# A change to a kernel

A Trainium2 kernel in Tile. Each change is traced through the code before it is run; then its result is given, and at the end why.

## The inputs

From the reference program:

~~~python
D_MODEL = 2048
BATCH = 1
SEQ = 1024
DEPTH = 1
DEC_BATCH = 1
DEC_SEQ = 512
PAST_LEN = 128
N_MEM = 256
DIL_PAIRS = ((128, 1), (512, 4), (2048, 16))
N_DIL = 3
A_HEADS = 4
A_HD = 128
A_WIDTH = A_HEADS * A_HD
B_HEADS = 8
Q_LORA = 512
KV_LORA = 512
D_NOPE = 128
D_ROPE = 64
D_V = 128
B_WIDTH = B_HEADS * D_V
ROPE_BASE = 10000.0
Q_BLOCK = 128
C_HEADS = 4
C_HD = 128
C_WIDTH = C_HEADS * C_HD
D_MIX = A_WIDTH + B_WIDTH + C_WIDTH
N_BUCKETS = 32
MAX_DISTANCE = 1024
EPS = 1e-6
NEG = -1e30
IN_SIZES = (N_DIL * A_WIDTH, A_WIDTH, A_WIDTH, A_WIDTH,
            Q_LORA, KV_LORA, D_ROPE, B_WIDTH,
            C_WIDTH, C_WIDTH)
D_IN = sum(IN_SIZES)
kernel_name = 'hybrid_dilated_mla_memory_encoder'
_drawn_inputs = setup_inputs
def setup_inputs(seed: int = 0) -> dict:
    key = jax.random.key(seed)
    ks = jax.random.split(key, 16)
    def w(k, shape, fan_in):
        return jax.random.normal(k, shape, jnp.float32) * (fan_in ** -0.5)
    def gain(k, dim):
        return 1.0 + 0.01 * jax.random.normal(k, (DEPTH, dim), jnp.float32)
    return {
        'x_prompt': jax.random.normal(ks[0], (BATCH, SEQ, D_MODEL), jnp.float32),
        'x_sample': jax.random.normal(ks[1], (DEC_BATCH, DEC_SEQ, D_MODEL), jnp.float32),
        'mem_prompt': jax.random.normal(ks[2], (BATCH, N_MEM, D_MODEL), jnp.float32),
        'mem_sample': jax.random.normal(ks[3], (DEC_BATCH, N_MEM, D_MODEL), jnp.float32),
        'pre_gain': gain(ks[4], D_MODEL),
        'w_in': w(ks[5], (DEPTH, D_MODEL, D_IN), D_MODEL),
        'q_gain': gain(ks[6], Q_LORA),
        'w_uq': w(ks[7], (DEPTH, Q_LORA, B_HEADS * (D_NOPE + D_ROPE)), Q_LORA),
        'kv_gain': gain(ks[8], KV_LORA),
        'w_ukv': w(ks[9], (DEPTH, KV_LORA, B_HEADS * (D_NOPE + D_V)), KV_LORA),
        'mem_gain': gain(ks[10], D_MODEL),
        'w_mem_kv': w(ks[11], (DEPTH, D_MODEL, 2 * C_WIDTH), D_MODEL),
        'w_out': w(ks[12], (DEPTH, D_MIX, D_MODEL), D_MIX),
        'post_gain': gain(ks[13], D_MODEL),
        'rel_bias': 0.5 * jax.random.normal(ks[14], (N_BUCKETS, N_DIL * A_HEADS), jnp.float32),
    }
def setup_inputs(seed=0):
    import zlib
    import numpy as np
    out = dict(_drawn_inputs(seed))
    spreads = {}
    factors = {'pre_gain': 4.446, 'q_gain': 8.0, 'kv_gain': 8.0, 'mem_gain': 8.0, 'post_gain': 7.833}
    for name, (base, spread) in spreads.items():
        noise = np.random.default_rng([zlib.crc32(name.encode()), seed]).standard_normal(out[name].shape)
        drawn = base * np.exp(spread * noise) if base else spread * noise
        out[name] = __import__('jax').numpy.asarray(drawn.astype(out[name].dtype))
    for name, factor in factors.items():
        out[name] = (out[name] * factor).astype(out[name].dtype)
    return out
~~~

## The kernel

This version passes the check below. Parts that the changes do not touch are left out, as marked.

~~~python
from contextlib import ExitStack
import numpy as np
import concourse.bass as bass
import concourse.tile as tile
from concourse import mybir
from concourse.masks import make_identity
from concourse._compat import with_exitstack
F32 = mybir.dt.float32
F32R = mybir.dt.float32r
AF = mybir.ActivationFunctionType
ALU = mybir.AluOpType
AX = mybir.AxisListType
IN_ORDER = {mybir.EngineType.PE, mybir.EngineType.Activation, mybir.EngineType.DVE, mybir.EngineType.Pool,
            mybir.EngineType.SP}
PSUM = bass.MemoryType.PSUM
DRAM = bass.MemoryType.DRAM
P = 128
D = 2048
NC_D = D // P
T_P, T_S = 1024, 512
NT = T_P + T_S
# ... lines 22 to 50 left out
class Timeline:
    def __init__(self):
        self.at = {}
    def put(self, step, fn, *args):
        self.at.setdefault(step, []).append((fn, args))
    def run(self, step):
        for fn, args in self.at.pop(step, []):
            fn(*args)
@with_exitstack
def hybrid_layer(ctx: ExitStack, tc: tile.TileContext, x_prompt, x_sample, mem_prompt, mem_sample,
# ... lines 61 to 63 left out
    w_in, w_uq, w_ukv, w_mem_kv, w_out = (w[0] for w in (w_in, w_uq, w_ukv, w_mem_kv, w_out))
    x_rows = lambda t: (x_prompt[0, t:t + P, :] if t < T_P else x_sample[0, t - T_P:t - T_P + P, :])
    y_rows = lambda t: (y_prompt[0, t:t + P, :] if t < T_P else y_sample[0, t - T_P:t - T_P + P, :])
    consts = ctx.enter_context(tc.tile_pool(name="consts", bufs=1))
    dram = ctx.enter_context(tc.tile_pool(name="scratch", bufs=1, space=DRAM))
    def pool(**kw):
        return tc.tile_pool(reuse_waits="tile", **kw)
    def scratch(name, shape):
        return dram.tile(list(shape), F32, name=name)
    qaT = [scratch(f"qaT{i}", (P, NT)) for i in range(12)]
    kaT = [scratch(f"kaT{i}", (P, NT)) for i in range(4)]
    agT = [scratch(f"agT{i}", (P, NT)) for i in range(4)]
    cT = {k: scratch(f"c{k}T", (512, NT)) for k in ("q", "kv")}
    krT = scratch("krT", (64, NT))
    ksT = scratch("ksT", (P, NT))
    bgT = [scratch(f"bgT{i}", (P, NT)) for i in range(8)]
    xqT = [scratch(f"xqT{i}", (2 * P, NT)) for i in range(4)]
    xgT = [scratch(f"xgT{i}", (P, NT)) for i in range(4)]
    va = scratch("va", (NT, 512))
    mkT = [scratch(f"mkT{i}", (2 * P, 2 * N_MEM)) for i in range(4)]
    mv = scratch("mv", (2, 2 * N_MEM, 512))
    qnT = [scratch(f"qnT{i}", (P, NT)) for i in range(8)]
    qrT = [scratch(f"qrT{i}", (P, NT)) for i in range(4)]
    knT = [scratch(f"knT{i}", (P, NT)) for i in range(8)]
    vb = [scratch(f"vb{i}", (NT, 256)) for i in range(4)]
# ... lines 89 to 94 stand in the diff
    make_identity(nc, ident)
    eps = consts.tile([P, 1], F32, name="eps")
    nc.vector.memset(eps, EPS)
    warm = consts.tile([P, 1], F32, name="warm")
    nc.scalar.activation(warm, eps, AF.Copy, scale=2.0)
    def gain_columns(name, g, n):
# ... lines 101 to 103 left out
    def f(ap):
        return ap.bitcast(F32)
# ... lines 106 to 108 left out
    ps_m = low.enter_context(pool(name="ps_m", bufs=6, space=PSUM))
    ps_t = low.enter_context(pool(name="ps_t", bufs=2, space=PSUM))
    tail = ExitStack()
    sp = tail.enter_context(pool(name="sp", bufs=4, side="right"))
    with ExitStack() as ph:
        ap = {}
        for names in (("A11", "A12"), ("S3", "S2")):
            ap.update(dict.fromkeys(names, ph.enter_context(pool(name="operands" + names[0], bufs=1))))
        rp = ph.enter_context(pool(name="ring", bufs=7))
        ap.update(dict.fromkeys(("A22", "S1", "S4"), ph.enter_context(pool(name="operands", bufs=1))))
        op = ph.enter_context(pool(name="weights", bufs=5))
        ep = ph.enter_context(pool(name="small", bufs=1))
        LEAD = 4
        steps, before, after = [], Timeline(), Timeline()
        def ring(name, *shape):
            return rp.tile([P] + list(shape), F32, tag="ring", name=name)
# ... lines 125 to 129 left out
            return sp.tile([P, 512], F32, tag="st", name="st")
        def store_parts(out, st, i):
            H = ep.tile([P, 512], F32R, tag="junk" + "vs"[i % 2], name="H")
# ... lines 133 to 136 left out
        def split_weights(shape, src, scale=1.0, engine=nc.vector):
            H = op.tile([P] + shape, F32R, tag="H", name="wH")
            L = op.tile([P] + shape, F32R, tag="L", name="wL")
# ... lines 140 to 146 left out
        def row_squares(x, parts, ss):
            for i, k, engine in parts:
                junk = ep.tile([P, 512], F32, tag="junk" + engine, name="junk")
# ... lines 150 to 164 left out
        OPS = ("A11", "A12", "S3", "S2", "A22", "S1", "S4")
        MI = 13
        MP = (4,30)
# ... lines 168 to 176 left out
        def mem_weights(col, k, c0=0, c1=4):
# ... lines 178 to 205 left out
            def prep():
                engine = nc.gpsimd if MP[0] <= c + col // 32 < MP[1] else nc.vector
                mem["op"].append(split_weights([512], mem["w", col, c // 4][:, c % 4, :], engine=engine))
            def run():
                if c == 0:
                    mem["acc"] = [product_bank() for _ in range(4)]
                wH, wL = mem["op"].pop(0)
                hH, hL = (t[:, c % 4, :] for t in mem["h", c // 4])
                for j, a in enumerate(mem["acc"]):
                    s = slice(P * j, P * j + P)
                    for i, (w, h) in enumerate(((wH, hH), (wH, hL), (wL, hH))):
                        lhsT, rhs = (w[:, s], h) if col == 0 else (h[:, s], w)
                        nc.tensor.matmul(a, lhsT=lhsT, rhs=rhs, start=(c == 0 and i == 0),
                                         stop=(c == NC_D - 1 and i == 2))
# ... lines 220 to 251 left out
        for col in (0, 512):
            for c in range(NC_D):
                steps.append(mem_step(col, c))
        X, R, A, ss, rc, rows = {}, {}, {}, {}, {}, {}
# ... lines 256 to 270 left out
            rows[b, t] = as_rows(rc[b, t], 2, stage() if b else ep.tile([P, 512], F32, tag="T3", name="rr", bufs=2))
# ... lines 272 to 291 left out
            return ap["A22"].tile([P, 8, 256], F32, tag=tag, name="h") if tag else place_ring(n)
        def place_ring(n):
            return ring("h", 8, 256)
        SUMS = {"S3": ("A11", "A21", -1), "S1": ("A21", "A22", 1), "S2": ("A22", "S3", -1), "S4": ("A12", "S2", -1)}
# ... lines 296 to 313 left out
        def pair(b, col, dest, finish, scale=1.0):
# ... lines 315 to 318 left out
            def load(k):
                B[k] = ring("w", 8, 256)
                nc.sync.dma_start(B[k], w_in[1024 * k:1024 * k + 1024, col:col + 256].rearrange("(c p) n -> p c n", p=P))
# ... lines 322 to 336 left out
                        T3[i] = ep.tile([P, 4, P], F32, tag="T3", name="T3", bufs=2)
# ... lines 338 to 340 left out
            def t3(i):
                T3[i] = ep.tile([P, 4, P], F32, tag="T3", name="T3", bufs=2)
                nc.gpsimd.tensor_sub(T3[i], block(1, 1, i), block(0, 1, i))
            def t1(i):
                nc.gpsimd.tensor_sub(block(0, 0, i), block(0, 1, i), block(0, 0, i))
            def t2(i):
                nc.gpsimd.tensor_sub(block(0, 1, i), block(1, 1, i), block(0, 0, i))
            def t4(i):
                nc.gpsimd.tensor_sub(block(1, 0, i), block(0, 1, i), block(1, 0, i))
            def prep(j, i):
                if b and j < 2:
                    src = B["first"][:, 8 * j + 4 * i:8 * j + 4 * i + 4, :]
                elif j == 2:
                    src = T3[i]
                else:
                    src = block(*((0, 0), (1, 0), None, (0, 1), (1, 0), (0, 0), (1, 1))[j], i)
                parts[j, i] = split_weights([4, P], src, scale)
            def run(j, i):
                if i == 0:
                    M[j] = product_bank()[:, :256]
                wH, wL = parts.pop((j, i))
                hH, hL = A[b, OPS[j]]
                for c in range(4):
                    for x, (w, h) in enumerate(((wH, hH), (wH, hL), (wL, hH))):
                        nc.tensor.matmul(M[j], lhsT=w[:, c, :], rhs=h[:, 4 * i + c, :], start=(i == c == x == 0),
                                         stop=(i == 1 and c == 3 and x == 2))
# ... lines 367 to 406 left out
            def finish(n, st):
                c = slice(512 * b, 512 * b + 512)
                if kind == "parts":
                    return store_parts((out[n][:P, c], out[n][P:, c]), st, n)
                if kind == "silu":
                    nc.scalar.activation(st, st, AF.Silu)
                nc.sync.dma_start(out[n][:, c], st)
# ... lines 414 to 425 left out
            def finish(n, st):
                got[n] = st
                if n:
                    for i in range(2):
                        before.put(now[0] + 2 + i, turn, i)
            return finish
        now = [0]
        def key_rope(b):
            t0 = len(steps)
            K, parts = {}, {}
            def load():
                K["w"] = ring("rw", NC_D, 64)
                nc.sync.dma_start(K["w"], w_in[:, C_KR:C_KR + 64].rearrange("(c p) n -> p c n", p=P))
            def change():
                nc.vector.tensor_sub(K["w"][:, 8:, :], K["w"][:, 8:, :], K["w"][:, :8, :])
            def prep(j, i):
                W = op.tile([P, 4, P], F32R, tag="H", name="rW")
                c = (0, 8, 8)[j] + 4 * i
                src = K["w"][:, c:c + 4, :]
                nc.scalar.copy(W[:, :, :64], src)
                nc.vector.tensor_sub(W[:, :, 64:], src, f(W[:, :, :64]))
                parts[j, i] = W
            def run(j, i):
# ... lines 449 to 451 left out
                for t, n in (((0, "A11"), (1, "S1")), ((0, "A12"),), ((1, "A22"),))[j]:
                    a = K["acc"][:, 256 * t:256 * t + 256]
                    hH, hL = A[b, n]
                    for c in range(4):
# ... lines 456 to 458 left out
                        nc.tensor.matmul(a[:64], lhsT=W[:, c, :64], rhs=hL[:, 4 * i + c, :], start=False, stop=last,
                                         skip_group_check=True)
            def leave():
                low, st = stage()[:64], stage()[:64]
                nc.scalar.copy(low, K["acc"][64:])
                nc.vector.tensor_add(st, K["acc"][:64], low)
                nc.sync.dma_start(krT[:, 512 * b:512 * b + 512], st)
# ... lines 466 to 471 left out
        CR, SQ = {}, {}
        def low_rank(b, kind, u):
# ... lines 474 to 477 left out
            def finish(n, st):
                low_rank_square(kind, st, u == n == 0)
                if u == n == 1:
                    before.put(now[0] + 4, low_rank_sums, kind)
                    before.put(now[0] + 8, low_rank_norm, b, kind)
            return dest, finish
        def low_rank_square(kind, s, first):
# ... lines 485 to 487 left out
            else:
                s2 = ep.tile([P, 512], F32, tag="junks", name="s2")
# ... lines 490 to 496 left out
            SQ[kind] = ep.tile([P, 4, 2], F32, tag="col", name="col", bufs=2)
            nc.scalar.activation(SQ[kind], pc[:, :8].rearrange("p (a b) -> p a b", b=2), AF.Sqrt, bias=eps, scale=1.0 / 512)
            nc.vector.reciprocal(SQ[kind], SQ[kind])
        def low_rank_norm(b, kind):
# ... lines 501 to 503 left out
            raw = CR[kind]
# ... lines 505 to 524 left out
        def hankel(g, off, parts, w):
            u = u_rows[g]
            return bass.AP(tensor=u.tensor, offset=u.offset + off, ap=[[1, parts], [U_LEN, 4], [1, w]])
        kinds = ((0, P, 256), (1, P, 256), (2, 64, P), (2, 32, P))
        def bias_load(k):
            g, blk, w = kinds[k]
            t = ring("hk", 2, 4, 256)
# ... lines 532 to 538 left out
                    q0 = P - blk - blk * i
                    nc.sync.dma_start(hk[q0:q0 + blk, :, blk * i:blk * i + blk], hankel(2, 192 - blk, blk, blk))
        def bias_turn(k, h):
            w = kinds[k][2]
            pb = turn_bank()
            nc.tensor.matmul(pb[:, :w], lhsT=BT["fl"], rhs=BT[k][:, 0, h, :w], start=True, stop=True)
# ... lines 545 to 550 stand in the diff
        def quarters(b, at, place, kept):
            for t in range(2):
                load, squares, inverse, turn, pace = at[t]
                for k in range(2):
                    before.put(load, x_load, b, t, k)
                    for i in range(2):
                        before.put(squares + pace * (2 * k + i) // 4, x_squares, b, t, k, i)
                before.put(inverse, x_inverse, b, t)
                before.put(turn - (2 if kept else 1), x_spread, b, t)
                for k in range(2):
                    for c in range(0, 8, 2):
                        before.put(turn + pace * (8 * k + c) // 8, x_turn, b, t, k, c, place)
                    if kept:
                        before.put(turn + pace * (k + 1), h_store, b, QUARTERS[t][k], QUARTERS[t][k])
        def operands(b, t0, splits):
# ... lines 566 to 568 left out
        def sums(b, t0, at, places, pace):
            for n in at:
                for i in range(2):
                    before.put(t0 + at[n] + pace * i, combine, b, n, places[n], i, nc.vector)
        quarters(0, ((8, 10, 12, 15, 2), (10, 13, 15, 18, 2)), place_first, False)
# ... lines 574 to 576 left out
        for b in range(3):
# ... lines 578 to 587 left out
            for u in range(2):
                pair(b, C_XQ + 256 * u, plain, store(xqT[2 * u:2 * u + 2], b, "parts"), A_SCALE)
# ... lines 590 to 599 left out
            end = len(steps)
            if b == 0:
                s = start + 6 + 14 * 5
                before.put(s, bias_fetch)
                for g in range(3):
                    before.put(s + 7 + 2 * g, bias_rows, g)
                for k in range(4):
# ... lines 607 to 612 stand in the diff
                HL, HC, HS, pace = ((6,7,8,20),(12,16,20,26),(16,20,24,30),2)
                for n, at in zip(("A11", "A21", "A22", "A12"), HL):
                    before.put(s + at, h_load, b + 1, n)
                places = {"S3": "A11", "S1": "A21", "S2": "A22", "S4": "A12"}
                sums(b + 1, s, dict(zip(places, HC)), places, pace)
                for n, at in zip(places, HS):
                    before.put(s + at, h_store, b + 1, n, places[n])
                for n, at in AL.items():
                    before.put(end - 14 + at, h_load, b + 1, n)
                operands(b + 1, end - 14, AT)
        n_steps, ready = len(steps), 0
        with tc.manual_schedule(engines=IN_ORDER):
            for t in range(-LEAD, n_steps):
                now[0] = t
                before.run(t)
                while ready < min(n_steps, t + (2 if t < 20 else LEAD) + 1):
                    steps[ready][0]()
                    ready += 1
                if t >= 0:
                    steps[t][1]()
                after.run(t)
        now[0] = n_steps
        last_leave = lambda rest=before, at=n_steps: rest.run(at)
    with ExitStack() as ph:
        lp = ph.enter_context(pool(name="lp", bufs=3))
# ... lines 638 to 641 left out
        def bank():
            return ps.tile([P, 512], F32, tag="acc", name="acc")
# ... lines 644 to 646 left out
        def fetch_c(kind, s):
            CN[kind, s] = []
            for c in range(0, 4, 2):
                raw = lp.tile([P, 2, 512], F32, tag="craw", name="craw", bufs=2)
# ... lines 651 to 653 left out
        def split_c(kind, s, engine):
            H, L = halves(cp.tile([P, 2, 4, 512], F32R, tag="c", name="c"))
# ... lines 656 to 660 left out
        W, RAW = {}, {}
        def fetch(key, src):
            raw = lp.tile([P, 4, P], F32, tag="sraw", name="sraw")
# ... lines 664 to 669 left out
        def split_w(key):
            H = lp.tile([P, 4, P], F32R, tag="sH", name="sH", bufs=2)
            L = lp.tile([P, 4, P], F32R, tag="sL", name="sL", bufs=2)
# ... lines 673 to 675 left out
        def up_block(kind, key, s, out, scale):
            wH, wL = W[key]
            H, L = CN[kind, s]
# ... lines 679 to 690 left out
            def leave():
                if key[0] == "qr":
                    return leave_rotated()
                st = sp.tile([P, 512], F32, tag="st", name="lst", bufs=2)
                if scale is None:
                    nc.vector.tensor_copy(st, a)
                else:
                    nc.vector.tensor_scalar(st, a, scale, None, op0=ALU.mult)
                nc.sync.dma_start(out[:, 512 * s:512 * s + 512], st)
# ... lines 700 to 707 left out
            st = sp.tile([P, 512], F32, tag="st", name="qrst", bufs=2)
# ... lines 709 to 752 left out
            def leave():
                st = sp.tile([P, 2, 256], F32, tag="st", name="lstv", bufs=2)
                nc.vector.tensor_copy(st, a.rearrange("p (a b) -> p a b", a=2))
                nc.sync.dma_start(vb[g][P * t:P * t + 2 * P, :].rearrange("(a p) e -> p a e", p=P), st)
# ... lines 757 to 771 left out
        order = [(i, s) for s in range(3) for i in range(2)] + [(i, s) for i in range(2, len(units)) for s in range(3)]
# ... lines 773 to 1021 left out
        before, after = Timeline(), Timeline()
# ... lines 1023 to 1082 left out
    with ExitStack() as ph:
        kp = ph.enter_context(pool(name="kp", bufs=6))
        parts = {n: ph.enter_context(pool(name=f"parts_{n}", bufs=2 + (n == "v"))) for n in "kvqr"}
        xc = ph.enter_context(pool(name="xc", bufs=2))
        bp = ph.enter_context(pool(name="bp", bufs=2))
        def bank(tag, bufs=1):
            return ps_b.tile([P, 512], F32, tag=tag, name=tag, bufs=bufs)
        KS, HD, RW = {}, {}, {}
        def fetch_key_rope(r, queue=nc.sync):
            t0, T = REQS[r]
            KS[r] = kp.tile([P, T], F32R, tag=f"ks{r}", name="ks", bufs=1)
            queue.dma_start(f(KS[r]), ksT[:, t0:t0 + T])
        def fetch(r, h, n, queue=nc.sync):
            t0, T = REQS[r]
            c = slice(t0, t0 + T)
            raw = kp.tile([P, T_P], F32, tag="raw", name="hraw", bufs=6)[:, :T]
# ... lines 1099 to 1107 left out
        def split(r, h, n, engine=nc.gpsimd):
            T = REQS[r][1]
            x = RW.pop((r, h, n))
            H = parts[n].tile([P, T_P], F32R, tag="H", name=n + "H")[:, :T]
            L = parts[n].tile([P, T_P], F32R, tag="L", name=n + "L")[:, :T]
# ... lines 1113 to 1157 left out
        O = {}
# ... lines 1159 to 1170 left out
                def leave():
                    c = slice(t0 + 512 * qb, t0 + 512 * qb + 512)
                    y = sp.tile([P, 512], F32, tag="y", name="y")
                    nc.vector.tensor_mul(y, o, GT.pop(u))
                    nc.sync.dma_start(yT[4 + h][:, c], y)
# ... lines 1176 to 1251 left out
        prep = Timeline()
        AT = ((-4, 1, 3, 5, 7), (-4, 0, 1, 2, 4))
        for j, hd in enumerate(heads[1:], 1):
            first = 4 * next(i for i, u in enumerate(units) if u[:2] == hd)
# ... lines 1256 to 1260 left out
        first = 4 * next(i for i, u in enumerate(units) if u[0] == 1)
        prep.put(first - 9, fetch_key_rope, 1)
        with tc.manual_schedule(engines=IN_ORDER):
# ... lines 1264 to 1271 left out
            low, tail = ExitStack(), ExitStack()
# ... lines 1273 to 1276 left out
            n_steps = 4 * len(units) + 6
# ... lines 1278 to 1280 left out
            for t in range(n_steps):
# ... lines 1282 to 1284 left out
                fn, args = mem_items[t - M0] if 0 <= t - M0 < len(mem_items) else (lambda: None, ())
# ... lines 1286 to 1300 left out
                if old:
                    n = REQS[old[0]][1] // P
                    for kc in range(j % 4 * n // 4, (j % 4 + 1) * n // 4):
                        chunks.append((old, kc) + turn(old, kc))
                if u:
                    exps(u + (k,), S, nm)
                if later and fn is mem_turn:
                    later = later() and None
                prep.run(t)
                chunks = [(o, kc) + rest(pp, H) for o, kc, pp, H in chunks]
# ... lines 1311 to 1313 left out
                    later()
                if u and k == 3:
                    fetch_gate(u)
                for c in waiting:
                    last_leave = weigh(*c)
                    if last_leave and t < n_steps - 1:
# ... lines 1320 to 1589 stand in the diff
def kernel(**inputs):
    import concourse.bacc as _bacc
    import concourse.tile as _tile
    from concourse import mybir as _mybir
    from concourse.bass_utils import run_bass_kernel_spmd as _run
    nc = _bacc.Bacc("TRN2", target_bir_lowering=False, num_devices=1)
# ... lines 1596 to 1598 left out
    for name, a in given:
        arrays[f"in_{name}_dram"] = a
        args.append(nc.dram_tensor(f"in_{name}_dram", a.shape, _mybir.dt.from_np(a.dtype), kind="ExternalInput").ap())
    for i, (shape, dtype) in enumerate(_OUTS):
        dt = _mybir.dt.from_np(np.dtype(dtype))
        args.append(nc.dram_tensor(f"out_{i}_dram", shape, dt, kind="ExternalOutput").ap())
# ... lines 1605 to 1607 left out
    return tuple(r.results[0][f"out_{i}_dram"] for i in range(len(_OUTS)))
~~~

## The check

Each version is built for the chip and then run in the instruction-level simulator with its race detector on. The run must end, and the outputs must be finite and agree with the reference within bounds. A version can fail by a data race, a semaphore race, a deadlock, NaN or inf, wrong values, a read of memory that it has not written, or a refusal by the build. The simulator fills memory that was never written with NaN and refuses most reads of bytes that still belong to an earlier tile. Tile gives a tile its slot at its first write; tiles of one tag take their slots in the order in which the code first writes them, while other ready work may be reordered; a deadlock over slots is found when the kernel is built.

## Change 1, to the kernel above

~~~diff
--- before.py
+++ after.py
@@ -89,6 +89,7 @@
     yT4 = [scratch(f"yT{i}", (4 * P, NT)) for i in range(4)]
     yT = [yT4[i // 4][P * (i % 4):P * (i % 4) + P, :] for i in range(16)]
     z_all = scratch("z", (NT, D))
+    WO = [[scratch(f"wo{n}{cb}", (P, 8 * 512)) for n in range(4)] for cb in range(2)]
     biasT = [scratch(f"biasT{i}", (P, 4, w)) for i, w in enumerate((256, 256, P, P))]
     u_rows = [scratch(f"u{g}", (4, U_LEN)) for g in range(3)]
     ident = consts.tile([P, P], F32, name="ident")
@@ -545,6 +546,32 @@
             nc.vector.tensor_copy(BT[k][:, 1, h, :w], pb[:, :w])
             if h == 3:
                 nc.sync.dma_start(biasT[k], BT[k][:, 1, :, :w])
+        def out_load(cb, c):
+            WOT[cb, c] = t = ring("wo", 2, 1024)
+            for k in range(2):
+                r = 1024 * k + P * c
+                nc.sync.dma_start(t[:, k, :], w_out[r:r + P, 1024 * cb:1024 * cb + 1024])
+            if c % 4 == 0:
+                WOT[cb, "t3"] = ring("wo3", 4, 512)
+        def out_sums(cb, c, i):
+            lo, hi = slice(0, 512), slice(512, 1024)
+            t, t3 = WOT[cb, c], WOT[cb, "t3"][:, c % 4, :]
+            sub = nc.gpsimd.tensor_sub
+            if i == 0:
+                sub(t3, t[:, 1, hi], t[:, 0, hi])
+            elif i == 1:
+                sub(t[:, 0, lo], t[:, 0, hi], t[:, 0, lo])
+            elif i == 2:
+                sub(t[:, 0, hi], t[:, 1, hi], t[:, 0, lo])
+            else:
+                sub(t[:, 1, lo], t[:, 1, lo], t[:, 0, hi])
+        def out_store(cb, c):
+            t = WOT.pop((cb, c))
+            for n, src in ((0, t[:, 0, :512]), (1, t[:, 0, 512:]), (3, t[:, 1, :512])):
+                nc.sync.dma_start(WO[cb][n][:, 512 * c:512 * c + 512], src)
+            if c % 4 == 3:
+                nc.sync.dma_start(WO[cb][2][:, 512 * c - 1536:512 * c + 512], WOT[cb, "t3"].rearrange("p c n -> p (c n)"))
+        WOT = {}
         AT={"A11": 2, "A12": 4, "S3": 6, "S2": 8, "A22": 13, "S1": 15, "S4": 17}
         LP=(("A12",1),("S3",1),("S2",1),("A22",1),("S1",1))
         AL={"A11": -5, "A12": -3, "S3": 0, "S2": 2, "A22": 8, "S1": 9, "S4": 11}
@@ -607,6 +634,13 @@
                     before.put(s + 14 + 14 * k, bias_load, k)
                     for h in range(4):
                         before.put(s + 20 + 14 * k + h, bias_turn, k, h)
+            if b == 2:
+                for i in range(16):
+                    s = start + 20 + 18 * i
+                    before.put(s, out_load, i // 8, i % 8)
+                    for k in range(4):
+                        before.put(s + 7 + 2 * k, out_sums, i // 8, i % 8, k)
+                    before.put(s + 15, out_store, i // 8, i % 8)
             if b < 2:
                 quarters(b + 1, [(s, s + 5, s + 9, s + 14, 4) for s in (end - 9 * 14, end - 6 * 14)], place_ring, True)
                 s = end - 56
@@ -1320,270 +1354,225 @@
                         last_leave()
                 waiting = chunks
     with ExitStack() as ph:
-        slots = {0: ph.enter_context(pool(name="operands0", bufs=1))}
-        lp = ph.enter_context(pool(name="parts_l", bufs=5))
-        t3p = ph.enter_context(pool(name="sums", bufs=2))
-        gp = ph.enter_context(pool(name="gain", bufs=2))
-        slots[3] = ph.enter_context(pool(name="operands3", bufs=1))
-        hp = ph.enter_context(pool(name="parts_h", bufs=5))
-        zp = ph.enter_context(pool(name="zp", bufs=4))
-        rp = ph.enter_context(pool(name="raws", bufs=6))
-        wp = ph.enter_context(pool(name="quarters", bufs=6))
+        wp = ph.enter_context(pool(name="w_raw", bufs=4))
+        hp = ph.enter_context(pool(name="w_parts", bufs=3))
+        yp = ph.enter_context(pool(name="y_raw", bufs=4))
+        zp = ph.enter_context(pool(name="z_out", bufs=6))
+        slots = {0: ph.enter_context(pool(name="slot0", bufs=1))}
+        gp = ph.enter_context(pool(name="stats", bufs=1))
+        LEAD, HT, NQ = 2, 768, 6
+        before, after = Timeline(), Timeline()
+        A, RAW, WR, WS, BK, AT_, Z = {}, {}, {}, {}, {}, {}, {}
+        S2 = gp.tile([P, 2 * NQ, 4], F32, name="zss")
+        INV = gp.tile([P, 2 * NQ], F32, name="zinv")
+        rooted = gp.tile([P, 2 * NQ], F32, name="zroot")
+        part = {n: [scratch(f"z{n}{cb}", (HT, 512)) for cb in range(2)] for n in "aUW"}
+        s2_raw = scratch("s2raw", (8 * P, HT))
+        def y_load(n, c):
+            t, k = {"A11": (0, 0), "A12": (0, 1), "A21": (1, 0), "A22": (1, 1)}[n]
+            i = 8 * k + c
+            RAW[n, c] = yp.tile([P, HT], F32, tag="y", name="y")
+            nc.sync.dma_start(RAW[n, c], yT[i][:, HT * t:HT * t + HT])
+        def y_sum(out, x, y, c, sign=-1):
+            o = RAW[x if sign > 0 else y, c]
+            (nc.gpsimd.tensor_add if sign > 0 else nc.gpsimd.tensor_sub)(o, RAW[x, c], RAW[y, c])
+            RAW[out, c] = o
+        def y_split(n, slot, c, engine=nc.vector):
+            A[n, c] = slots[slot].tile([P, 2, HT], F32R, tag=f"s{slot}{c}", name=n)
+            H, L = A[n, c][:, 0], A[n, c][:, 1]
+            nc.scalar.copy(H, RAW[n, c])
+            engine.tensor_sub(L, RAW[n, c], f(H))
+        def s2_store(c):
+            nc.sync.dma_start(s2_raw[P * c:P * c + P, :], RAW["S2", c])
+        def s2_load(c):
+            RAW["S2", c] = yp.tile([P, HT], F32, tag="y", name="y")
+            nc.sync.dma_start(RAW["S2", c], s2_raw[P * c:P * c + P, :])
+        def w_source(j, cb, c):
+            if j in (0, 1, 6):
+                r = P * c + 1024 * (j > 0)
+                col = 1024 * cb + 512 * (j == 6)
+                return w_out[r:r + P, col:col + 512]
+            return WO[cb][{2: 2, 3: 0, 4: 1, 5: 3}[j]][:, 512 * c:512 * c + 512]
+        def w_load(s):
+            j, cb, c = order[s]
+            WR[s] = wp.tile([P, 512], F32, tag="w", name="w")
+            nc.sync.dma_start(WR[s], w_source(j, cb, c))
+        def w_split(s):
+            j, cb, c = order[s]
+            if s >= n_steps - 8:
+                t = slots[1].tile([P, 2, 512], F32R, tag=f"s1{c}", name="wHL")
+            else:
+                t = hp.tile([P, 2, 512], F32R, tag="w", name="wHL")
+            nc.scalar.copy(t[:, 0], WR[s])
+            nc.vector.tensor_sub(t[:, 1], WR.pop(s), f(t[:, 0]))
+            WS[s] = t
         OPS = ("A11", "A12", "S3", "S1", "S2", "A22", "S4")
-        LEAD, n_b = 4, NT // 512
-        AB = ((-13,0,6,12),(-20,-10,0,10),(-20,-10,0,10))
-        AL = 5
-        AS = {"A11": 0, "A12": 1, "A22": 2, "S3": 3, "S1": 4, "S2": 5, "S4": 7}
-        A0 = {"A11": 0, "A12": 1, "A22": 2, "S3": 8, "S1": 9, "S2": 13, "S4": 15}
-        AM = {"S3": 1, "S1": 2, "S2": 3, "S4": 4}
-        LP = ()
-        steps, before, after = [], Timeline(), Timeline()
-        A, R, G, S2, INV = {}, {}, {}, {}, {}
-        def raw(name):
-            return rp.tile([P, 2, 512], F32, tag="raw", name=name)
-        def y_load(b, s, queue=nc.sync):
-            for k in range(2):
-                t = raw("y")
-                R[b, s, f"A1{k + 1}"], R[b, s, f"A2{k + 1}"] = t[:, :, :256], t[:, :, 256:]
-                c = 2 * s % 4
-                queue.dma_start(t, yT4[2 * k + s // 2][P * c:P * c + 2 * P, 512 * b:512 * b + 512].rearrange(
-                    "(c p) t -> p c t", p=P))
-        SUMS = {"S3": ("A11", "A21", -1), "S1": ("A21", "A22", 1), "S2": ("A22", "S3", -1), "S4": ("A12", "S2", -1)}
-        def y_sum(b, s, n, engine):
-            x, y, sign = SUMS[n]
-            R[b, s, n] = R[b, s, x]
-            (engine.tensor_add if sign > 0 else engine.tensor_sub)(R[b, s, x], R[b, s, x], R[b, s, y])
-        def y_split(b, s, n, engine):
-            t = slots[s].tile([P, 2, 2, 256], F32R, tag=f"{n}{s}", name=n)
-            nc.scalar.copy(t[:, 0], R[b, s, n])
-            engine.tensor_sub(t[:, 1], R[b, s, n], f(t[:, 0]))
-            A[b, s, n] = t[:, 0], t[:, 1]
-        def rows_of(b, h):
-            t0 = 512 * b + 256 * h
+        FIRST = {0: 0, 1: 1, 2: 2, 3: 4, 4: 4, 5: 2, 6: 4}
+        def product(s, q):
+            j, cb, c = order[s]
+            if c == 0 and FIRST[j] == j:
+                BK[q] = ps.tile([P, 512], F32, tag="acc", name="acc")
+            y, w = A[OPS[j], c], WS[s]
+            t = slice(P * q, P * q + P)
+            for x, (a, b) in enumerate(((0, 0), (1, 0), (0, 1))):
+                nc.tensor.matmul(BK[q], lhsT=y[:, a, t], rhs=w[:, b], start=(c == 0 and x == 0 and FIRST[j] == j),
+                                 stop=(c == 7 and x == 2), skip_group_check=True)
+        def rows_of(t, q):
+            t0 = HT * t + P * q
             x, y = (x_prompt, y_prompt) if t0 < T_P else (x_sample, y_sample)
             t0 -= 0 if t0 < T_P else T_P
-            return tuple(v[0, t0:t0 + 256].rearrange("(q p) n -> p q n", p=P) for v in (x, y))
-        def z_rows(b, h):
-            return z_all[512 * b + 256 * h:512 * b + 256 * h + 256].rearrange("(q p) n -> p q n", p=P)
-        def squares(b, t, k, src):
-            if b not in S2:
-                S2[b] = zp.tile([P, 4, 5], F32, tag="zss", name="zss", bufs=2)
-                nc.vector.memset(S2[b], 0.0)
-            junk = gp.tile([P, 512], F32, tag="junk", name="junk", bufs=1)[:, :src.shape[-1]]
-            nc.scalar.activation(junk, src, AF.Square, accum_out=S2[b][:, t, k:k + 1])
-        def root(b, t, n):
-            s1 = zp.tile([P, n], F32, tag="zs1", name="zs1", bufs=4)
-            nc.vector.tensor_reduce(s1, S2[b][:, t:t + n, :], axis=AX.X, op=ALU.add)
-            nc.scalar.activation(s1, s1, AF.Sqrt, bias=eps, scale=1.0 / D)
-            for i in range(n):
-                INV[b, t + i] = s1[:, i:i + 1]
-            G["s1", b, t] = s1
-        def inverse(b, t):
-            s1 = G.pop(("s1", b, t))
-            nc.vector.reciprocal(s1, s1)
-        def finish_load(b, h, cb, make=raw):
-            c = slice(512 * cb, 512 * cb + 512)
-            z, x = make("z") if cb < 3 or make is raw else None, make("x")
-            if z is not None:
-                nc.sync.dma_start(z, z_rows(b, h)[:, :, c])
-            nc.sync.dma_start(x, rows_of(b, h)[0][:, :, c])
-            G[b, h, cb, "xz"] = x, z
-        def finish_rows(b, h, cb):
-            x, z = G[b, h, cb, "xz"]
-            for q in range(2):
-                nc.vector.scalar_tensor_tensor(z[:, q, :], z[:, q, :], INV[b, 2 * h + q], x[:, q, :], op0=ALU.mult,
-                                               op1=ALU.add)
-        def finish_store(b, h, cb):
-            nc.sync.dma_start(rows_of(b, h)[1][:, :, 512 * cb:512 * cb + 512], G.pop((b, h, cb, "xz"))[1])
-        def columns(b, cb):
-            t0 = len(steps)
-            final = b == n_b - 1 and cb == 3
-            order = [(s, j) for s in range(4) for j in range(7)]
-            if final:
-                order = [(s, j) for j in (0, 2, 3, 4, 5, 1, 6) for s in range(4)]
-            place = {sj: t0 + i for i, sj in enumerate(order)}
-            B, T3, M, O, parts = {}, {}, {}, {}, {}
-            def load(s, queue=nc.sync):
-                for k in range(2):
-                    t = raw("w") if t0 == s == 0 or final and s > 1 else wp.tile([P, 2, 512], F32, tag="w", name="w")
-                    B[k, 0, s], B[k, 1, s] = t[:, :, :256], t[:, :, 256:]
-                    r = 1024 * k + 256 * s
-                    queue.dma_start(t, w_out[r:r + 256, 512 * cb:512 * cb + 512].rearrange("(c p) n -> p c n", p=P))
-            def load_gain():
-                G[b, cb] = gp.tile([P, 512], F32, tag="gain", name="gain")
-                nc.sync.dma_start(G[b, cb], bass.AP(tensor=post_gain.tensor, offset=post_gain.offset + 512 * cb,
-                                                    ap=[[0, P], [1, 512]]))
-            def t3(s):
-                T3[s] = t3p.tile([P, 2, 256], F32, tag="T3", name="T3")
-                nc.gpsimd.tensor_sub(T3[s], B[1, 1, s], B[0, 1, s])
-            def t1(s):
-                nc.gpsimd.tensor_sub(B[0, 0, s], B[0, 1, s], B[0, 0, s])
-            def t2(s):
-                nc.gpsimd.tensor_sub(B[0, 1, s], B[1, 1, s], B[0, 0, s])
-            def t4(s):
-                to = (0, 1, s) if final else (1, 0, s)
-                nc.gpsimd.tensor_sub(B[to], B[0, 1, s], B[1, 0, s])
-            def prep(s, j):
-                src = T3[s] if j == 2 else B[((0, 0), (1, 0), None, (0, 0), (0, 1), (int(not final), int(final)), (1, 1))[j] + (s,)]
-                H = hp.tile([P, 2, 256], F32R, tag="wH", name="wH")
-                L = lp.tile([P, 2, 256], F32R, tag="wL", name="wL")
-                nc.scalar.copy(H, src)
-                nc.vector.tensor_sub(L, src, f(H))
-                parts[s, j] = H, L
-            def product(m, q, s, j, first):
-                wH, wL = parts[s, j]
-                yH, yL = A[b, s, OPS[j]]
-                for c in range(2):
-                    for x, (a, w) in enumerate(((yH, wH), (yH, wL), (yL, wH))):
-                        nc.tensor.matmul(m, lhsT=a[:, c, P * q:P * q + P], rhs=w[:, c, :], start=(first and c == x == 0),
-                                         stop=(s == 3 and c == 1 and x == 2), skip_group_check=True)
-            def bank():
-                return ps.tile([P, 2, 256], F32, tag="acc", name="acc")
-            def run(s, j):
-                if final and j == 6:
-                    if s == 3:
-                        for q in range(2):
-                            M[j, q] = bank()[:, 0, :]
-                            for n in range(4):
-                                product(M[j, q], q, n, j, n == 0)
-                            tail_rows(q)
-                    return
-                if s == 0:
-                    M[j] = bank()
-                for q in range(2):
-                    product(M[j][:, q, :], q, s, j, s == q == 0)
-            lo, hi = slice(0, 256), slice(256, 512)
-            def leave(j):
-                add, sub = nc.vector.tensor_add, nc.vector.tensor_sub
-                if j == 0:
-                    O[0], O[1] = (zp.tile([P, 2, 512], F32, tag="z", name="z") for _ in range(2))
-                    nc.scalar.copy(O[1][:, :, lo], M[0])
-                    if final:
-                        nc.scalar.copy(O[0][:, :, lo], M[0])
-                elif j == 1:
-                    add(O[0][:, :, lo], O[0 if final else 1][:, :, lo], M[1])
-                elif j == 4:
-                    add(O[1][:, :, lo], O[1][:, :, lo], M[4])
-                    add(O[0][:, :, hi], O[1][:, :, lo], M[3])
-                elif j == 4.5:
-                    add(O[1][:, :, hi], O[0][:, :, hi], M[2])
-                    add(O[1][:, :, lo], O[1][:, :, lo], M[2])
-                elif j == 5:
-                    sub(O[1][:, :, lo], O[1][:, :, lo], M[5])
-                elif j == 6:
-                    add(O[0][:, :, hi], O[0][:, :, hi], M[6])
-            def rows_squares(h):
-                for q in range(2):
-                    squares(b, 2 * h + q, cb, O[h][:, q, :])
-            def gained(h, c=slice(0, 512), engine=nc.vector):
-                for q in range(2):
-                    engine.tensor_mul(O[h][:, q, c], O[h][:, q, c], G[b, cb][:, c])
-                if not final:
-                    nc.sync.dma_start(z_rows(b, h)[:, :, 512 * cb:512 * cb + 512], O[h])
-            def tail_tile(name):
-                s, n = G["tail"].pop(0)
-                return slots[s].tile([P, 2, 512], F32, tag=f"{n}{s}", name="tail")
-            def tail_piece(h, q, k, pool):
-                x, z = G[b, h, k, "xz"]
-                x, z, s1 = x[:, q, :], (O[h] if k == 3 else z)[:, q, :], INV[b, 2 * h + q]
-                if pool:
-                    nc.scalar.activation(z, z, AF.Copy, scale=s1)
-                    nc.gpsimd.tensor_add(z, z, x)
-                else:
-                    nc.vector.scalar_tensor_tensor(z, z, s1, x, op0=ALU.mult, op1=ALU.add)
-            def tail_store(h, k, q=slice(0, 2)):
-                z = O[h] if k == 3 else G[b, h, k, "xz"][1]
-                nc.sync.dma_start(rows_of(b, h)[1][:, q, 512 * k:512 * k + 512], z[:, q, :])
-            def tail_early():
-                for q in range(2):
-                    squares(b, q, cb, O[0][:, q, lo])
-                gained(0, lo, nc.gpsimd)
-            def tail_first():
-                root(b, 2, 2)
-                gained(1)
-                inverse(b, 2)
-            def tail_hi(k):
-                for q in range(2):
-                    tail_piece(1, q, k, k == 1)
-                tail_store(1, k)
-            def tail_rows(q):
-                o = O[0][:, q, hi]
-                nc.vector.tensor_add(o, o, M[6, q])
-                squares(b, q, 4, o)
-                nc.vector.tensor_mul(o, o, G[b, cb][:, hi])
-                if q:
-                    tail_lo(0, (3,))
-                root(b, q, 1)
-                inverse(b, q)
-                tail_lo(q, (1, 0, 2, 3) if q else (1, 0, 2))
-            def tail_lo(q, ks):
-                for k in ks:
-                    tail_piece(0, q, k, k == 1)
-                for k in sorted(ks, key=lambda k: k == 1):
-                    tail_store(0, k, q)
-            for s in range(4):
-                before.put(place[s, 0] + YW, load, s, *([nc.gpsimd] if t0 == s == 0 else []))
-                for j, o, fn in ((2, YT[0], t3), (3, YT[1], t1), (4, YT[2], t2), (5, YT[3], t4)):
-                    after.put(place[s, j] + o, fn, s)
-            before.put(t0 + 4, load_gain)
-            for s, j in order:
-                steps.append((lambda s=s, j=j: prep(s, j), lambda s=s, j=j: run(s, j)))
-            for j, at in ((0, 1), (1, 1), (4, 2), (4.5, 3), (5, 3 - 2 * final)):
-                before.put(place[3, int(j)] + at, leave, j)
-            if final:
-                after.put(place[3, 5] + 1, rows_squares, 1)
-                after.put(place[3, 5] + 2, tail_first)
-                for k, at in ((0, 3), (2, 4), (1, 5), (3, 6)):
-                    after.put(place[3, 5] + at, tail_hi, k)
-                after.put(place[3, 1] + 2, tail_early)
-                G["tail"] = [(s, n) for n in ("A11", "S3", "S1", "S2") for s in range(4)]
-                for i, (h, k) in enumerate((h, k) for h in (1, 0) for k in range(4)):
-                    before.put(t0 + (5, 6, 9, 10, 13, 14, 17, 18)[i], finish_load, b, h, k, tail_tile)
+            return x[0, t0:t0 + P], y[0, t0:t0 + P]
+        def load_part(n, cb, q):
+            Z[n, cb, q] = ap_.tile([P, 512], F32, tag=f"a{q}", name="z" + n)
+            nc.sync.dma_start(Z[n, cb, q], part[n][cb][P * q:P * q + P, :])
+        def load_gain(k):
+            g = gp.tile([P, 512], F32, tag="gain", name="gain", bufs=2)
+            nc.sync.dma_start(g, bass.AP(tensor=post_gain.tensor, offset=post_gain.offset + 512 * k, ap=[[0, P], [1, 512]]))
+            Z["gain", k] = g
+        def squares(t, q, k, src):
+            junk = gp.tile([P, 512], F32, tag="junk", name="junk")
+            nc.scalar.activation(junk, src, AF.Square, accum_out=S2[:, NQ * t + q, k:k + 1])
+        def keep(t, q, k, st):
+            squares(t, q, k, st)
+            nc.vector.tensor_mul(st, st, Z["gain", k])
+            if (t, k) != (1, 2):
+                nc.sync.dma_start(z_all[HT * t + P * q:HT * t + P * q + P, 512 * k:512 * k + 512], st)
+        def leave(s, q):
+            j, cb, c = order[s]
+            st = zp.tile([P, 512], F32, tag="z", name="z")
+            lo, hi = 2 * cb, 2 * cb + 1
+            if j in (0, 1):
+                nc.scalar.copy(st, BK[q])
+                if j:
+                    keep(0, q, lo, st)
             else:
-                for fn, at in enumerate(YE):
-                    before.put(place[3, 6] + at, *((leave, 6), (rows_squares, 1), (rows_squares, 0), (gained, 1), (gained, 0))[fn])
-        YE = (2,4,5,6,8)
-        YW = -14
-        YT = (-7,-6,-6,-6)
-        YF_ALL = (None,(30,8,10),(26,5,10))
-        for b in range(n_b):
-            start = len(steps)
-            for s in range(4):
-                at = start + AB[b][s]
-                before.put(at - AL, y_load, b, s, *([nc.gpsimd] if b == s == 0 else []))
-                for n in AS:
-                    before.put(at + (AS if b or s else A0)[n], y_split, b, s, n, nc.gpsimd if (s, n) in LP else nc.vector)
-                for n in AM:
-                    before.put(at + AM[n], y_sum, b, s, n, nc.gpsimd)
-            for cb in range(4):
-                columns(b, cb)
-            if b:
-                YF = YF_ALL[b]
-                before.put(start + YF[0] - 3, root, b - 1, 0, 4)
-                before.put(start + YF[0], inverse, b - 1, 0)
-                for k in range(8):
-                    s = start + YF[0] + YF[1] * k
-                    before.put(s, finish_load, b - 1, k // 4, k % 4)
-                    before.put(s + YF[2], finish_rows, b - 1, k // 4, k % 4)
-                    before.put(s + YF[2] + 2, finish_store, b - 1, k // 4, k % 4)
-        n_steps, ready = len(steps), 0
+                part_in = Z["a" if j in (3, 4, 6) else "W" if j == 2 else "U", cb, q]
+                nc.vector.tensor_add(st, part_in, BK[q])
+                if j in (2, 5, 6):
+                    keep(j != 6, q, lo if j == 5 else hi, st)
+            if j in (0, 3, 4):
+                nc.sync.dma_start(part[{0: "a", 4: "U", 3: "W"}[j]][cb][P * q:P * q + P, :], st)
+            return st
+        def inverse(t, q, n):
+            s = slice(NQ * t + q, NQ * t + q + n)
+            nc.vector.tensor_reduce(rooted[:, s], S2[:, s, :], axis=AX.X, op=ALU.add)
+            nc.scalar.activation(rooted[:, s], rooted[:, s], AF.Sqrt, bias=eps, scale=1.0 / D)
+            nc.vector.reciprocal(INV[:, s], rooted[:, s])
+        COLS = ((0, 1024, 0), (1536, 2048, 1024))
+        def finish_load(t, q, tags):
+            z, x = (slots[int(n[1])].tile([P, 1536], F32, tag=n, name="tail") for n in tags)
+            rest = yp.tile([P, 512], F32, tag="y", name="rest")
+            r = slice(HT * t + P * q, HT * t + P * q + P)
+            for a, b, o in COLS:
+                nc.sync.dma_start(z[:, o:o + b - a], z_all[r, a:b])
+                nc.sync.dma_start(x[:, o:o + b - a], rows_of(t, q)[0][:, a:b])
+            nc.sync.dma_start(rest, rows_of(t, q)[0][:, 1024:1536])
+            if t == 0:
+                st = zp.tile([P, 512], F32, tag="z", name="zr")
+                nc.sync.dma_start(st, z_all[r, 1024:1536])
+                Z["own", t, q] = st
+            Z["fin", t, q] = z, x, rest
+        def finish(t, q, split=False):
+            z, x, rest = Z.pop(("fin", t, q))
+            own, v = Z.pop(("own", t, q)), INV[:, NQ * t + q:NQ * t + q + 1]
+            out = rows_of(t, q)[1]
+            stt = nc.vector.scalar_tensor_tensor
+            if split:
+                u = slice(1024, 1536)
+                nc.scalar.activation(z[:, u], z[:, u], AF.Copy, scale=v)
+                nc.gpsimd.tensor_add(z[:, u], z[:, u], x[:, u])
+                stt(own, own, v, rest, op0=ALU.mult, op1=ALU.add)
+                nc.sync.dma_start(out[:, 1024:1536], own)
+                u = slice(0, 1024)
+                stt(z[:, u], z[:, u], v, x[:, u], op0=ALU.mult, op1=ALU.add)
+            else:
+                stt(own, own, v, rest, op0=ALU.mult, op1=ALU.add)
+                nc.sync.dma_start(out[:, 1024:1536], own)
+                stt(z, z, v, x, op0=ALU.mult, op1=ALU.add)
+            for a, b, o in COLS:
+                nc.sync.dma_start(out[:, a:b], z[:, o:o + b - a])
+        order = [(j, cb, c) for js in ((0, 1), (4, 3, 6), (2, 5)) for cb in range(2) for j in js for c in range(8)]
+        n_steps = len(order)
+        at = {x: i for i, x in enumerate(order)}
+        for s in range(n_steps):
+            before.put(max(s - 5, -8 + s // 2), w_load, s)
+            before.put(s - LEAD, w_split, s)
+        for c in range(8):
+            for n, slot, first in (("A11", 0, at[0, 0, c]), ("A12", 1, at[1, 0, c])):
+                before.put(first - 4, y_load, n, c)
+                before.put(first - 2, y_split, n, slot, c)
+            s = 9 + 2 * c
+            for i, n in enumerate(("A11", "A21", "A22")):
+                before.put(s, y_load, n, c)
+            before.put(s + 1, y_sum, "S3", "A11", "A21", c)
+            before.put(s + 2, y_sum, "S2", "A22", "S3", c)
+            before.put(s + 3, y_split, "S2", 2, c)
+            before.put(s + 3, s2_store, c)
+            s = at[0, 1, c]
+            before.put(s + 1, y_load, "A21", c)
+            before.put(s + 1, y_load, "A22", c)
+            before.put(s + 3, y_sum, "S1", "A21", "A22", c, 1)
+            before.put(s + 4, y_split, "S1", 0, c)
+            s = at[1, 1, c] + 3
+            before.put(s, y_load, "A12", c)
+            before.put(s, s2_load, c)
+            before.put(s + 2, y_sum, "S4", "A12", "S2", c)
+            before.put(s + 3, y_split, "S4", 1, c)
+            s = at[4, 1, c] + 3
+            before.put(s, y_load, "A11", c)
+            before.put(s, y_load, "A21", c)
+            before.put(s + 2, y_sum, "S3", "A11", "A21", c)
+            before.put(s + 3, y_split, "S3", 2, c)
+            s = at[3, 1, c] + 5
+            before.put(s, y_load, "A22", c)
+            before.put(s + 2, y_split, "A22", 0, c)
+        for cb in range(2):
+            for q in range(NQ):
+                before.put(at[4, cb, 1 + q // 2], load_part, "a", cb, q)
+                before.put(at[2, cb, 4 + q // 2], load_part, "W", cb, q)
+                before.put(at[5, cb, 4 + q // 2], load_part, "U", cb, q)
+            for j, k in ((1, 2 * cb), (6, 2 * cb + 1), (2, 2 * cb + 1), (5, 2 * cb)):
+                before.put(at[j, cb, 2], load_gain, k)
+        s = at[2, 0, 0]
+        before.put(s + 1, inverse, 0, 0, NQ)
+        for q in range(NQ):
+            tags = [f"s1{2 * (q % 4) + i}" for i in range(2)]
+            before.put(s + 1 + 2 * q, finish_load, 0, q, tags)
+            before.put(s + 4 + 2 * q, finish, 0, q)
+            tags = [f"s2{2 * (q % 4) + i}" for i in range(2)]
+            if q < 4:
+                before.put(at[5, 1, 0] - 7 + 2 * q, finish_load, 1, q, tags)
         with tc.manual_schedule(engines=IN_ORDER):
-            for t in range(-24, n_steps + 1):
+            for t in range(-8, n_steps - 7):
                 if t == -2:
                     last_leave()
                 if t == 0:
                     low.close()
                     tail.close()
                     for s in (1, 2):
-                        slots[s] = ph.enter_context(pool(name=f"operands{s}", bufs=1))
+                        slots[s] = ph.enter_context(pool(name=f"slot{s}", bufs=1))
+                    ap_ = ph.enter_context(pool(name="a_in", bufs=1))
                     ps = ph.enter_context(pool(name="ps4", bufs=8, space=PSUM))
                 before.run(t)
-                while ready < min(n_steps, t + LEAD + 1):
-                    steps[ready][0]()
-                    ready += 1
-                if 0 <= t < n_steps:
-                    steps[t][1]()
+                if 0 <= t < n_steps - 8:
+                    c = order[t][2]
+                    for q in range(NQ):
+                        product(t, q)
+                        if c == 7:
+                            leave(t, q)
                 after.run(t)
+            for t in range(n_steps - 7, n_steps + 20):
+                before.run(t)
+            done = None
+            for q in range(NQ):
+                for t in range(n_steps - 8, n_steps):
+                    product(t, q)
+                st = leave(n_steps - 1, q)
+                Z["own", 1, q] = st
+                inverse(1, q, 1)
+                finish(1, q, q == NQ - 1)
+                if q < 2:
+                    finish_load(1, q + 4, [f"s2{2 * q + i}" for i in range(2)])
 _INS = ['x_prompt', 'x_sample', 'mem_prompt', 'mem_sample', 'pre_gain', 'w_in', 'q_gain', 'w_uq', 'kv_gain', 'w_ukv',
         'mem_gain', 'w_mem_kv', 'w_out', 'post_gain', 'rel_bias']
 _OUTS = [((1, T_P, D), 'float32'), ((1, T_S, D), 'float32')]
~~~

### Trace

1. Hunks in order.
 - Hunk 1: new DRAM scratch `WO[cb][n]`, (128, 4096) each.
 - Hunk 2: `out_load`, `out_sums`, `out_store`. Ring tiles `wo` [2,1024] and `wo3` [4,512], 8192 B each, on tag "ring" (7 slots); Pool subtractions; SP stores into `WO`.
 - Hunk 3: 16 such jobs for `b == 2`, 18 steps apart.
 - Hunk 4: the output projection rewritten. Pools w_raw 4, w_parts 3, y_raw 4, z_out 6, stats 1, slots 0/1/2, a_in, and PSUM ps4 with 8 banks. New DRAM `part` and `s2raw`; a step table `order` of 112 entries.

2. Ring tiles. Both shapes come to 8192 B, equal to `ring("w", 8, 256)`. Job i runs at start+20+18i: load at +0, sums at +7 to +13, store at +15. Each `wo` dies before the next job begins. A `wo3` spans four jobs (+7 to +69). Could that pin the ring? At most one `wo` and one `wo3` are held together, leaving five slots for the pairs, and slots come from a free pool rather than by rotation. The lifetimes of the pair tiles are in left-out lines, so this closes only as far as the printed lines go.

3. Algebra of the W sums. `sub(t3, t[:, 1, hi], t[:, 0, hi])` gives T3 = B22-B12. Then T1 = B12-B11 replaces B11, T2 = B22-T1 replaces B12, and `sub(t[:, 1, lo], t[:, 1, lo], t[:, 0, hi])` gives B21-T2 = -T4. `out_store` puts T1, T2, -T4 in WO 0, 1, 3 and T3 in WO 2 after four c. Offset `512 * c - 1536` is 0 at c=3 and 2048 at c=7. `w_source` maps j 2,3,4,5 to WO 2,0,1,3, which matches OPS S3, S1, S2, A22. Closed.

4. SBUF after t=0, in bytes. Three slot pools of 8 x 6144 = 147456; w_raw 8192; w_parts 12288; y_raw 12288; z_out 12288; a_in 12288; stats 4096+2048 plus small tiles, about 6432. The sum is 211232 against about 212,800, so about 1,600 remain for `consts`, of which `ident` takes 512. The other constants are partly left out; it appears to fit, tightly. The tail tiles [P,1536] are 6144 B, equal to [2,768]. PSUM is 8 banks.

5. Product groups. Does every output block get all its terms? j=4 starts a bank (M6); leave adds "a" and stores U = M1+M6. j=3 continues the bank and with "a" gives W = M1+M6+M5. j=6 adds M3 and gives C12. j=2 starts again and W+M7 = C22; j=5 continues and U+M7-A22·T4 = C21. Those close.
 For j=1, `FIRST = {0: 0, 1: 1, ...}` allocates a new bank with start set, so the bank holds only A12·B21. `leave` does `nc.scalar.copy(st, BK[q])` and then `keep(0, q, lo, st)`. Nothing adds M1, which went to `part["a"]`. C11 = M1+M2 is therefore stored as M2 alone: finite and wrong, whenever the program runs to the end.

6. Slots of the y_raw pool. Four bufs, tag "y". Indices: at[0,0,c] = c, at[1,0,c] = 8+c, at[0,1,c] = 16+c. The A12 loads sit at 4+c with splits at 6+c. The main triple loads A11, A21, A22 at s = 9+2c; S3 (in A21's tile) follows at s+1, S2 (same tile) at s+2, split and `s2_store` at s+3. The S1 loads of A21 and A22 sit at 17+c, their sum at 19+c and split at 20+c.
 First trip, step 9: A12 c=3 and c=4 are held, then A11 and A21 of c=0 fill the pool. A22 waits for the c=3 split on ACT and DVE, which depends on no later load. Proceeds.
 Step 11: the A22 load for c=1 waits for the A12 c=6 split, and the A12 c=7 load waits for S3 of c=1 on Pool, whose inputs are already loaded. Proceeds.
 Step 13: only A12 c=7 and the S2 tiles interfere. Proceeds.

7. Middle trip, step 17, where the S1 loads begin. Held on entry: from c=3 (s=15) the S3 tile and A22; its A11 was released by S3 at step 16. The c=2 S2 tile was stored at 16 and is free. Within a step the calls run in put order, by c.
 - c=0: `before.put(s + 1, y_load, "A21", c)` and the same for A22 take the two free slots. Four held.
 - c=3: Pool computes S2, which releases A22 of c=3.
 - c=4: the A11 load takes that slot. Four held: S2(c=3), A21(c=0), A22(c=0), A11(c=4).
 - c=4: the A21 load needs a fifth. Who can release one?

8. The four holders, one at a time.
 - S2(c=3): its last reader includes `nc.sync.dma_start(s2_raw[...], RAW["S2", c])` at step 18, on SP, after the waiting A21 load on that same queue.
 - A11(c=4): released by `y_sum` S3 of c=4 at step 18 on Pool, which reads A21(c=4), the very tile whose load waits.
 - A21(c=0) and A22(c=0): first read by the S1 sum at step 19, `nc.gpsimd.tensor_add`. Pool holds S3 of c=4 (step 18) ahead of it. A22 is released by that sum, A21 by the split after it.
 Could the scheduler move the S1 sum or the store forward? The loop is under `tc.manual_schedule(engines=IN_ORDER)`, and IN_ORDER lists both Pool and SP, so both keep the code's order. The Trainium skill also describes a wait before a DMA as sitting on the issuing sequencer, so a later store on that sequencer cannot pass it. The y tiles have one tag and are first written in code order, so A22(c=4) cannot be swapped in either. The cycle is SP load A21(c=4) → a slot → Pool S3(c=4) → that load, with SP's own store as the only other exit. It closes on every schedule.

9. Was the count on entry exact? S3 of c=3 is at step 16 and frees its A11; the store of c=2 is at 13+3 = 16, before step 17 on SP; A12 c=7 was split at 13. No other user of tag "y" is active then, since `rest` first appears in `finish_load`, much later. Exactly two slots are free, so the fifth request stands.

10. Remaining places. At c=7 the S1 loads (24) rename RAW A21/A22 before S2 at 25; the A22 bytes are the same values, so that is harmless. The yT reads: A11 with c=4 is loaded at t=0, after `last_leave` at -2. The matmuls with start=False after a leave keep their bank under `BK[q]`, and the written bits stay set as the skill's PSUM page states.

11. Two faults are found. C11 lacking A11·B11 would show only in the outputs. The y_raw cycle at step 17 lies in the scheduling of the kernel, so it is met first and does not depend on timing. The forecast is a deadlock over the four "y" slots, most likely reported by the build; failing that, wrong values would follow.

Verdict before the run: it deadlocks (chance of passing: 2 in 100).

### Result

The version deadlocked.

~~~text
DeadlockException: Deadlock detected!
Tile y_31264 (needed by I-31265, InstDMACopy from kernel.py::1375) is waiting for a slot of tag 'y' (without tag= or offset=, a tile's tag is its name) of pool 'y_raw' (bufs=4); all of that tag's slots are held by y_31160, y_31257, y_31259, y_31262.
If the tiles on a line above must be live at the same time, raise bufs= for their tag or give some of them another tag.
  line 1594, in kernel: with _tile.TileContext(nc) as tc:
~~~

## Trying a fix

Steps 7 and 8 found this deadlock: `y_31264` is the fifth request on the four "y" slots of `y_raw`, and the four printed holders are the tiles of step 8. Because step 4 leaves little room for a fifth slot, the repair separates the S1 loads from the triples. The missing product of step 5 and an early read of `z_all` are mended too.

~~~diff
--- before.py
+++ after.py
@@ -1408,5 +1408,5 @@
             WS[s] = t
         OPS = ("A11", "A12", "S3", "S1", "S2", "A22", "S4")
-        FIRST = {0: 0, 1: 1, 2: 2, 3: 4, 4: 4, 5: 2, 6: 4}
+        FIRST = {0: 0, 1: 0, 2: 2, 3: 4, 4: 4, 5: 2, 6: 4}
         def product(s, q):
             j, cb, c = order[s]
@@ -1509,10 +1509,10 @@
             before.put(s + 3, y_split, "S2", 2, c)
             before.put(s + 3, s2_store, c)
-            s = at[0, 1, c]
+            s = at[1, 1, c] + 2
             before.put(s + 1, y_load, "A21", c)
             before.put(s + 1, y_load, "A22", c)
             before.put(s + 3, y_sum, "S1", "A21", "A22", c, 1)
             before.put(s + 4, y_split, "S1", 0, c)
-            s = at[1, 1, c] + 3
+            s = at[4, 0, c] + 5
             before.put(s, y_load, "A12", c)
             before.put(s, s2_load, c)
@@ -1542,5 +1542,5 @@
             tags = [f"s2{2 * (q % 4) + i}" for i in range(2)]
             if q < 4:
-                before.put(at[5, 1, 0] - 7 + 2 * q, finish_load, 1, q, tags)
+                before.put(at[5, 1, 0] + 2 * q, finish_load, 1, q, tags)
         with tc.manual_schedule(engines=IN_ORDER):
             for t in range(-8, n_steps - 7):
~~~

The triples end at step 26. S1 loads run at 27 to 34 and splits end at 37; S4 loads run at 37 to 44. Both splits precede their products at 40 and 48. A stalled load waits only for an earlier chunk's split. `FIRST[1]` of 0 sums M1 and M2 in one bank. The t=1 finish loads, now from 104, follow the leave at 103 that writes `z_all` columns 1536 to 2048. Left-out lines and tight SBUF remain risks. Chance of passing: 82 in 100.

The patched version passed the check.

The run confirms the schedule: no slot deadlock remains, and the outputs agree with the reference. The patched version was not run on a chip. The patch cures the fault and keeps the whole rewrite. It gives up early preparation of S1 and S4, and the overlap of the t=1 finish loads with j=2 of the second `cb`. No run tested the `FIRST` or `finish_load` hunk alone. Another place for the S1 loads would need its own count, since later ones meet the S4 loads on the same four slots. The forecast's sentence on stalled loads was too narrow: an S1 or S4 load may also wait for an earlier chunk's sum, whose inputs are loaded before it, so that wait ends too.

## Why change 1 failed

The deciding rule comes from the message and the queue order: a tile waits for a free slot of its tag, and nothing queued behind that wait on an in-order engine can free one. Before the change each y tile was loaded once, six slots served tag "raw", and the sums were made in place with no store and reload.

Two more faults lay behind it. A product that opens its own bank loses the earlier one unless `leave` adds it: with `1: 1` in `FIRST`, C11 was A12·B21 alone.

A read that the code places before the write does not wait for it. `at[5, 1, 0] - 7 + 2 * q` is 97 to 103, while columns 1536 to 2048 of `z_all` for t=1 are written by the `leave` of step 103, which comes after `before.run(103)`. Those loads would have read memory not yet written.

On a chip. The build stops while the instructions are being ordered, so no program exists and nothing reaches a chip.

The trace in hindsight. Steps 7 and 8 decided it: the forecast named the tag, the step, all four holders and the waiting load. Step 9's recount of two free slots on entry holds.

Steps 2 and 4 rested on left-out lines (pair tiles, other constants). The patched version changes no pool and no ring tile, and it was built and passed, so the space of step 4 and the ring of step 2 are accepted.

The second fault, of step 5, is real in the code, and the patched version removes it with `1: 0`, so j=1 accumulates in the bank of j=0. Its wrong values were never run, since the build stopped first.

The trace did not reach a third fault, the t=1 `finish_load` calls placed before the last write of the `z_all` columns they read. Step 10 was the place for it. No run showed it either; it follows from the step numbers.

To carry over. When a rewrite loads several operands per step through one tag of few slots on an in-order queue, count the live tiles at the step where two load groups overlap, and check that at least one holder is released by work that neither sits behind the waiting load on that queue nor needs the tile it waits for, itself or through work ahead of it on its own engine. Then check that each scratch load stands after the write of every column it reads.
